# A change to a kernel

A Trainium2 kernel in Tile. Each change is traced through the code before it is run; then its result is given, and at the end why.

## The inputs

From the reference program:

~~~python
D_MODEL = 1024
BATCH = 1
SEQ = 512
DEPTH = 1
HEAD_DIM = 64
BLOCK = 128
EPS = 1e-6
NEG_INF = -1e30
SWA_Q_HEADS = 8
SWA_KV_HEADS = 2
SWA_WINDOW = 128
DIL_PATTERNS = ((128, 1), (512, 4), (2048, 16))
N_DIL = 3
DIL_HEADS = 4
SSM_GROUP = 16
SSM_GROUPS = 32
SSM_WIDTH = SSM_GROUP * SSM_GROUPS
SSM_STATE = 64
DT_MIN = 1e-3
DT_MAX = 1e-1
N_BRANCH = 3
FFN_DIM = 2816
CONV_WIDTH = 3
A_Q = SWA_Q_HEADS * HEAD_DIM
A_KV = SWA_KV_HEADS * HEAD_DIM
B_Q = N_DIL * DIL_HEADS * HEAD_DIM
B_KV = DIL_HEADS * HEAD_DIM
GATE_W = N_BRANCH * D_MODEL
IN_SPLITS = (A_Q, A_KV, A_KV, B_Q, B_KV, B_KV, SSM_WIDTH, GATE_W)
IN_WIDTH = A_Q + 2 * A_KV + B_Q + 2 * B_KV + SSM_WIDTH + GATE_W
kernel_name = "hybrid_swa_dilated_s5_gated_block"
~~~

The reference program's inputs, by name, type and shape:

~~~text
x: float32 [1, 512, 1024]
norm_mix: float32 [1, 1024]
w_in: float32 [1, 1024, 5632]
attn_sinks: float32 [1, 8]
ssm_lambda_re: float32 [1, 32, 64]
ssm_lambda_im: float32 [1, 32, 64]
ssm_log_dt: float32 [1, 32]
ssm_b_re: float32 [1, 32, 64, 16]
ssm_b_im: float32 [1, 32, 64, 16]
ssm_c_re: float32 [1, 32, 16, 64]
ssm_c_im: float32 [1, 32, 16, 64]
ssm_d: float32 [1, 512]
w_glu: float32 [1, 512, 512]
b_glu: float32 [1, 512]
w_branch_a: float32 [1, 512, 1024]
w_branch_b: float32 [1, 256, 1024]
w_branch_c: float32 [1, 512, 1024]
w_out: float32 [1, 1024, 1024]
norm_ffn: float32 [1, 1024]
w_up: float32 [1, 1024, 5632]
conv_w: float32 [1, 3, 5632]
conv_b: float32 [1, 5632]
w_down: float32 [1, 2816, 1024]
norm_final: float32 [1024]
~~~

## The kernel

This version passes the check below. Parts that the changes do not touch are left out, as marked.

~~~python
import math
from contextlib import ExitStack
import concourse.bass as bass
import concourse.tile as tile
from concourse import mybir
from concourse._compat import with_exitstack
from concourse.masks import make_identity
F32 = mybir.dt.float32
F32R = mybir.dt.float32r
I32 = mybir.dt.int32
AF = mybir.ActivationFunctionType
ALU = mybir.AluOpType
AX = mybir.AxisListType
NWARM = 32
AUX_FIRST = (20, 33, 35)
T = 512
DM = 1024
KD = DM // 128
NT = T // 128
FF = 2816
NF = FF // 128
EPS = 1e-6
NEG = -1e30
SCALE = 0.125
C_QA, C_KA, C_VA, C_QD, C_KD, C_VD, C_U, C_G = 0, 512, 640, 768, 1536, 1792, 2048, 2560
# ... lines 26 to 32 left out
):
    nc = tc.nc
    V, S, G, PE, SY = nc.vector, nc.scalar, nc.gpsimd, nc.tensor, nc.sync
    ctx.enter_context(tc.manual_schedule())
    const = ctx.enter_context(tc.tile_pool(name="const", bufs=1))
    st = ctx.enter_context(tc.tile_pool(name="st", bufs=4))
    hp_ = ctx.enter_context(tc.tile_pool(name="hT", bufs=1))
    yp = ctx.enter_context(tc.tile_pool(name="y8k", bufs=3))
    sl = ctx.enter_context(tc.tile_pool(name="sl", bufs=46))
    dr = ctx.enter_context(tc.tile_pool(name="dr", bufs=2, space=bass.MemoryType.DRAM))
    psp = ctx.enter_context(tc.tile_pool(name="psp", bufs=2, space=bass.MemoryType.PSUM))
    PSB = {"mm": 2, "sc": 2, "pt": 2, "o": 2}
    def slot(shape, dt=F32, name="s"):
        return sl.tile(shape, dt, tag="s", name=name)
    def y8(shape, dt=F32, name="y"):
        return yp.tile(shape, dt, tag="y8", name=name)
    def bank(tag, shape=(128, 512), name=None):
        return psp.tile(list(shape), F32, tag=tag, bufs=PSB[tag], name=name or tag)
    def cst(shape, name, dt=F32):
        return const.tile(shape, dt, name=name)
    def copy_act(o, i, scale=None):
        if scale is None:
            S.activation(o, i, AF.Copy)
        else:
            S.activation(o, i, AF.Copy, scale=scale)
    class Chunk:
        def __init__(self, loads, pieces):
            self.loads, self.defs, self.p = loads, pieces, {}
            self.own = pieces[0][2] is not None
        def load(self):
            self.raw = st.tile([128, 2048], F32, tag="raw", bufs=2, name="raw")
            for dst, src in self.loads:
                SY.dma_start(dst(self.raw), src)
        def split(self, i, hi_eng=None, lo_eng=None):
            shape, pairs, mk = self.defs[i]
            hi, lo = (mk or piece)(shape, "whi"), (mk or piece)(shape, "wlo")
            for view, src in pairs:
                r = src(self.raw)
                if hi_eng is None:
                    copy_act(view(hi), r)
                else:
                    hi_eng.tensor_copy(view(hi), r)
                (lo_eng or V).tensor_tensor(view(lo), r, view(hi).bitcast(F32), op=ALU.subtract)
            self.p[i] = (hi, lo)
    def piece(shape, tag):
        return st.tile(shape, F32R, tag=tag, name=tag)
    def full(t):
        return t
    def cols(w, c0, nl=1):
        def v(r):
            return r[:, :].rearrange("p (k n) -> p k n", n=256)
        wv = w.rearrange("(k p) n -> p k n", p=128)
        n = KD // nl
        c = Chunk([(lambda r, i=i: v(r)[:, i * n:i * n + n, :], wv[:, i * n:i * n + n, c0:c0 + 256])
                   for i in range(nl)],
                  [([128, 4, 256], [(lambda t: t[:, :, :], lambda r, i=i: v(r)[:, 4 * i:4 * i + 4, :])], None)
                   for i in range(2)])
        c.get = lambda k, a: tuple(t[:, k % 4, a * 128:a * 128 + 128] for t in c.p[k // 4])
        return c
    def qcols(w, cc):
        def v(r):
            return r[:, :].rearrange("p (k g n) -> p k g n", g=2, n=128)
        def src(r, i, j):
            return v(r)[:, 4 * i:4 * i + 4].rearrange("p k g (j d) -> p k j g d", j=2)[:, :, j, :, :]
        loads = []
        for g in range(2):
            c0 = C_QA + g * 256 + cc * 128
            loads.append((lambda r, g=g: v(r)[:, :, g, :],
                          w.rearrange("(k p) n -> p k n", p=128)[:, :, c0:c0 + 128]))
        c = Chunk(loads, [([128, 4, 2, 2, 64],
# ... lines 103 to 106 left out
    def rows(nk, n, loads):
        pc = 1024 // nk
        def v(r):
            return r[:, :].rearrange("p (k n) -> p k n", n=n)
        c = Chunk([(lambda r, d=d: d(v(r)), s) for d, s in loads],
                  [([128, nk, pc], [(lambda t: t[:, :, :], lambda r, i=i: v(r)[:, :, i * pc:(i + 1) * pc])], None)
                   for i in range(n // pc)])
        def get(k, a):
            o = a * 128 % pc
            return tuple(t[:, k, o:o + 128] for t in c.p[a * 128 // pc])
        c.get = get
        return c
    def krows(w, k0, nk, c0, mk=None):
        def v(r):
            return r[:, 0:nk * 512].rearrange("p (k n) -> p k n", n=512)
        c = Chunk([(v, w.rearrange("(k p) n -> p k n", p=128)[:, k0:k0 + nk, c0:c0 + 512])],
                  [([128, 2, 512], [(lambda t: t[:, :, :], lambda r, i=i: v(r)[:, 2 * i:2 * i + 2, :])], None)
                   for i in range(nk // 2)] if mk is None else
                  [([128, 1, 512], [(lambda t: t[:, :, :], lambda r, i=i: v(r)[:, i:i + 1, :])], mk)
                   for i in range(nk)])
        n = 2 if mk is None else 1
        c.get = lambda k: tuple(t[:, k % n, :] for t in c.p[k // n])
        return c
    def mm3(ps, w, xh, xl, first, last):
        wh, wl = w
        PE.matmul(ps, wh, xh, start=first, stop=False)
        PE.matmul(ps, wh, xl, start=False, stop=False)
        PE.matmul(ps, wl, xh, start=False, stop=last)
    def mm3m(ps, xh, xl, w, first, last):
        wh, wl = w
        PE.matmul(ps, xh, wh, start=first, stop=False)
        PE.matmul(ps, xh, wl, start=False, stop=False)
        PE.matmul(ps, xl, wh, start=False, stop=last)
    def tile_mm(ps, w, c, nk, act, o=slice(0, T)):
        for k in range(nk):
            xh, xl = act(k)
            mm3(ps[:, o], w.get(k, c), xh[:, o], xl[:, o], k == 0, k == nk - 1)
# ... lines 144 to 147 left out
    def add(chunk, fn):
        units.append((chunk, fn))
        return len(units) - 1
    def before(u, *fns):
        plan.setdefault(u, []).extend(fns)
    def run(first, live):
        order, start, last = [], [], {}
        for u, (c, _) in enumerate(units):
            if id(c) not in last:
                order.append(c)
                start.append(u)
            last[id(c)] = u
        state = {"loaded": 1, "live": live}
        done = [0] * len(order)
        done[0] = len(first.defs)
        def load_to(n):
            while state["loaded"] < min(n, len(order)):
                order[state["loaded"]].load()
                state["loaded"] += 1
# ... lines 167 to 204 left out
    def emit(fn):
        if deferring[0]:
            queue.append(fn)
        else:
            fn()
    def pump(n):
        for _ in range(min(n, len(queue))):
            queue.pop(0)()
    def ts(o, i, s1, op0, s2=None, op1=None):
        if op1 is None:
            emit(lambda: V.tensor_scalar(o, i, s1, None, op0=op0))
        else:
            emit(lambda: V.tensor_scalar(o, i, s1, s2, op0=op0, op1=op1))
        return o
    def stt(o, a, s, b, op0, op1):
        emit(lambda: V.scalar_tensor_tensor(o, a, s, b, op0=op0, op1=op1))
        return o
    def tt(o, a, b, op, eng=None):
        emit(lambda: (eng or V).tensor_tensor(o, a, b, op=op))
        return o
    mhalf, epsv = cst([128, 1], "mhalf"), cst([128, 1], "epsv")
    V.memset(mhalf, -0.5)
    V.memset(epsv, EPS)
    warm = cst([128, 1], "warm")
    S.activation(warm, mhalf, AF.Tanh)
# ... lines 230 to 232 left out
    def load_x(t):
        SY.dma_start(xa[t // 2][:, t % 2, :], x[0, t * 128:(t + 1) * 128, :])
# ... lines 235 to 261 left out
    sink = cst([128, 8], "sink")
    SY.dma_start(sink, attn_sinks.to_broadcast([128, 8]))
    hT = [hp_.tile([128, KD, T], F32R, tag=n, name=n) for n in ("hTh", "hTl")]
    stat = cst([128, 32], "stat")
    def rstd_of(dst, ss):
        V.tensor_scalar(dst, ss, 1.0 / DM, EPS, op0=ALU.mult, op1=ALU.add)
        G.tensor_tensor(dst, dst, mhalf.to_broadcast(list(dst.shape)), op=ALU.pow)
    def to_hT(pair, xs, gcol, dst, tags, hook=lambda: None):
        for kk in range(KD // 2):
# ... lines 271 to 276 left out
            for k in (2 * kk, 2 * kk + 1):
                S.activation(dst[0][:, k, o], pb[:, k % 2, :], AF.Copy, scale=gcol[:, k:k + 1])
            for k in (2 * kk, 2 * kk + 1):
                V.scalar_tensor_tensor(dst[1][:, k, o], pb[:, k % 2, :], gcol[:, k:k + 1],
# ... lines 281 to 285 left out
    def square1(t):
        junk = st.tile([128, DM], F32, tag="whi", name="junk")
        S.activation(junk, xa[t // 2][:, t % 2, :], AF.Square, accum_out=stat[:, t:t + 1])
    def rstd1(t):
        rstd_of(stat[:, 4 + t:5 + t], stat[:, t:t + 1])
    def scale1(t):
        xv, rs = xa[t // 2][:, t % 2, :], stat[:, 4 + t:5 + t]
        if t % 2 == 0:
            V.tensor_scalar(xv, xv, rs, None, op0=ALU.mult)
        else:
            copy_act(xv[:, 512:], xv[:, 512:], scale=rs)
            V.tensor_scalar(xv[:, :512], xv[:, :512], rs, None, op0=ALU.mult)
    def trans1(pair, hook=lambda: None):
        to_hT(pair, [lambda k, i=i: xa[pair][:, i, k * 128:(k + 1) * 128] for i in range(2)], vcol[:, 0:8], hT,
              ("pt", "sc", "pt", "sc"), hook)
    def h_act(k):
        return hT[0][:, k, :], hT[1][:, k, :]
# ... lines 303 to 305 left out
    def u_first(c):
        for a in range(2):
            ups[c, a] = bank("mm" if c == 0 else "o")
        half = KD // 2
        for kind, ks in ((0, range(KD)), (2, range(half)), (1, range(KD)), (2, range(half, KD))):
            for a in range(2):
                for k in ks:
                    w, xa_ = cu[c].get(k, a)[kind // 2], h_act(k)[kind % 2]
                    PE.matmul(ups[c, a][:, P0_], w, xa_[:, P0_], start=kind == 0 and k == 0,
                              stop=kind == 2 and k == KD - 1)
    def u_second(c):
        if c == 0:
            uT[0] = y8([128, 4, T], name="uT")
        for a in range(2):
            tile_mm(ups[c, a], cu[c], a, KD, h_act, P1_)
            copy_act(uT[0][:, 2 * c + a, :], ups[c, a])
# ... lines 322 to 327 left out
    def masks_pool():
        G.memset(maskA, 0.0)
        G.memset(maskB, 0.0)
        for m_, strict in ((maskA, 1), (maskB, 0)):
            G.affine_select(out=m_[:, 128:256], in_=m_[:, 128:256], pattern=[[-1, 128]], base=0,
                            channel_multiplier=1, compare_op=ALU.is_ge, fill=NEG)
            G.affine_select(out=m_[:, 0:128], in_=m_[:, 0:128], pattern=[[1, 128]], base=-strict,
                            channel_multiplier=-1, compare_op=ALU.is_ge, fill=NEG)
    def masks_dve():
        V.tensor_reduce(mod4, ident[:, :].rearrange("p (a b) -> p b a", b=4), axis=AX.X, op=ALU.add)
        V.tensor_scalar(mod4, mod4, -1.0, -NEG, op0=ALU.add, op1=ALU.mult)
        V.tensor_tensor(mask2[:, :].rearrange("p (a b) -> p a b", b=4),
                        maskB[:, 128:256].rearrange("p (a b) -> p a b", b=4),
                        mod4[:, None, :].to_broadcast([128, 32, 4]), op=ALU.min)
        V.tensor_scalar(nsink, sink, -1.0, None, op0=ALU.mult)
        V.tensor_reduce(i32, ident[:, :].rearrange("p (b c) -> p c b", c=32), axis=AX.X, op=ALU.add)
    cnt = [0]
    def tiny(n=16, dt=F32):
        cnt[0] += 1
        return cst([128, n], f"t{cnt[0]}", dt)[:, :]
    MUL, ADD, SUB = ALU.mult, ALU.add, ALU.subtract
    MAGIC = 12582912.0
    ex = [tiny() for _ in range(4)]
    exi = tiny(dt=I32)
    def exact_exp(o, i):
        c, k, r, p = ex
        ts(c, i, -87.0, ALU.max, 88.0, ALU.min)
        ts(k, c, 1.0 / math.log(2.0), MUL, MAGIC, ADD)
        ts(k, k, MAGIC, SUB)
        stt(r, k, -0.693359375, c, MUL, ADD)
        stt(r, k, 2.12194440e-4, r, MUL, ADD)
        ts(p, r, 1.0 / 5040.0, MUL)
        for f in (720.0, 120.0, 24.0, 6.0, 2.0, 1.0):
            stt(p, p, 1.0 / f, r, ADD, MUL)
        ts(exi, k, 127.0, ADD, 8388608.0, MUL)
        return stt(o, p, 1.0, exi.bitcast(F32), ADD, MUL)
    def exact_sincos(sn, cs, th):
        k, r, r2, s = ex
        ts(k, th, 2.0 / math.pi, MUL, MAGIC, ADD)
        ts(k, k, MAGIC, SUB)
        stt(r, k, -1.5703125, th, MUL, ADD)
        stt(r, k, -4.837512969970703125e-4, r, MUL, ADD)
        stt(r, k, -7.549789948768648e-8, r, MUL, ADD)
        tt(r2, r, r, MUL)
        ts(s, r2, -1.9515295891e-4, MUL)
        stt(s, s, 8.3321608736e-3, r2, ADD, MUL)
        stt(s, s, -1.6666654611e-1, r2, ADD, MUL)
        stt(s, s, 1.0, r, ADD, MUL)
        c = ts(tiny(), r2, 2.443315711809948e-5, MUL)
        stt(c, c, -1.388731625493765e-3, r2, ADD, MUL)
        stt(c, c, 4.166664568298827e-2, r2, ADD, MUL)
        stt(c, c, -0.5, r2, ADD, MUL)
        ts(c, c, 1.0, ADD)
        f = ts(tiny(), k, 0.25, MUL, -0.375, ADD)
        ts(f, f, MAGIC, ADD)
        ts(f, f, MAGIC, SUB)
        q = stt(tiny(), f, -4.0, k, MUL, ADD)
        e1, e2, e3 = (ts(tiny(), q, float(v), ALU.is_equal) for v in (1, 2, 3))
        odd = tt(tiny(), e1, e3, ADD)
        even = ts(tiny(), odd, -1.0, MUL, 1.0, ADD)
        sg = tt(tiny(), e2, e3, ADD)
        ts(sg, sg, -2.0, MUL, 1.0, ADD)
        cg = tt(tiny(), e1, e2, ADD)
        ts(cg, cg, -2.0, MUL, 1.0, ADD)
        a, b = tt(tiny(), s, even, MUL), tt(tiny(), c, odd, MUL)
        tt(a, a, b, ADD)
        tt(sn, a, sg, MUL)
        a, b = tt(tiny(), c, even, MUL), tt(tiny(), s, odd, MUL)
        tt(a, a, b, ADD)
        tt(cs, a, cg, MUL)
    def cmul(o, a, b, t, eng=None):
        tt(t[0], a[0], b[0], MUL, eng)
        tt(t[1], a[1], b[1], MUL, eng)
        tt(t[2], a[0], b[1], MUL, eng)
        tt(t[3], a[1], b[0], MUL, eng)
        tt(o[0], t[0], t[1], SUB, eng)
        tt(o[1], t[2], t[3], ADD, eng)
    pcol = cst([128, 48], "pcol")
    lr, li, ld, dcol = pcol[:, 0:16], pcol[:, 16:32], pcol[:, 32:48], vcol2[:, 32:48]
    dt_, mag, sn, cs, ar, ai, fr, fi, mag4 = (tiny() for _ in range(9))
    W, Vw, V0, V0b, DI, eb, ea = [], [], [], [], [], [], []
    def bc(v):
        return v[:, :, None].to_broadcast([128, 16, 16])
    def ssm_cols():
        pp = bank("o")
        PE.transpose(pp[:, 0:48], prow, ident[0:48, 0:48])
        V.tensor_copy(pcol, pp[:, 0:48])
    def ssm_cols2():
        pp = bank("sc")
        PE.transpose(pp[:, 0:48], vrow2, ident[0:48, 0:48])
        V.tensor_copy(vcol2, pp[:, 0:48])
        V.tensor_scalar(bglu_h, vcol2[:, 8:12], 0.5, None, op0=ALU.mult)
    def ssm_scalars():
        deferring[0] = True
        exact_exp(dt_, ld)
        exact_exp(mag, tt(tiny(), lr, dt_, MUL))
        exact_sincos(sn, cs, tt(tiny(), li, dt_, MUL))
        tt(ar, mag, cs, MUL)
        tt(ai, mag, sn, MUL)
        nr = ts(tiny(), ar, -1.0, ADD)
        den = tt(tiny(), lr, lr, MUL)
        tmp = tt(tiny(), li, li, MUL)
        tt(den, den, tmp, ADD)
        emit(lambda: V.reciprocal(den, den))
        tt(fr, nr, lr, MUL)
        tt(fi, ai, lr, MUL)
        tt(tmp, ai, li, MUL)
        tt(fr, fr, tmp, ADD)
        tt(fr, fr, den, MUL)
        tmp2 = tt(tiny(), nr, li, MUL)
        tt(fi, fi, tmp2, SUB)
        tt(fi, fi, den, MUL)
        tt(mag4, mag, mag, MUL)
        tt(mag4, mag4, mag4, MUL)
        deferring[0] = False
    def ssm_phase():
        ct = [tiny() for _ in range(4)]
        def csq(a):
            o = (tiny(), tiny())
            cmul(o, a, a, ct, G)
            return o
        pw = [csq(csq((cs, sn)))]
        for _ in range(6):
            pw.append(csq(pw[-1]))
        te, ta = slot([128, 2, 16, 16], name="eb"), slot([128, 2, 16, 8], name="ea")
        tc_ = slot([128, 4, 16, 8], name="esc")
        eb.extend(te[:, i] for i in range(2))
        ea.extend(ta[:, i] for i in range(2))
        for tab, lv, p0 in ((eb, 4, 0), (ea, 3, 4)):
            G.memset(tab[0][:, :, 0:1], 1.0)
            G.memset(tab[1][:, :, 0:1], 0.0)
            for l in range(lv):
                n = 1 << l
                p = [v[:, :, None].to_broadcast([128, 16, n]) for v in pw[p0 + l]]
                cmul([tab[i][:, :, n:2 * n] for i in range(2)], [tab[i][:, :, 0:n] for i in range(2)], p,
                     [tc_[:, i, :, 0:n] for i in range(4)], G)
    wt = []
    def ssm_b():
        deferring[0] = True
        W.append(y8([128, 2, 4, 16, 16], name="W"))
        wt.extend(slot([128, 2, 16, 16], name="wt") for _ in range(2))
        cmul([W[0][:, i, 3] for i in range(2)], [b[:, :, :] for b in braw], [bc(fr), bc(fi)],
             [t[:, i] for t in wt for i in range(2)])
        for tau in (2, 1, 0):
            cmul([W[0][:, i, tau] for i in range(2)], [W[0][:, i, tau + 1] for i in range(2)], [bc(ar), bc(ai)],
                 [t[:, i] for t in wt for i in range(2)])
        deferring[0] = False
    def ssm_c():
        v0 = slot([128, 2, 16, 16], name="V0")
        for i in range(2):
            pb = bank("pt")
            for a in range(4):
                PE.transpose(pb[:, a * 128:(a + 1) * 128], craw[i][:, a].rearrange("r d p -> r (d p)"), ident)
            pbv = pb[:, :].rearrange("p (q g h) -> p q g h", g=2, h=16)
            for g in range(2):
                copy_act(v0[64 * g:64 * g + 64, i], pbv[64 * g:64 * g + 64, :, g, :])
        V0.extend(v0[:, i] for i in range(2))
        DI.append(slot([128, 16, 32], name="DI"))
        tt(DI[0], i32[:, None, :].to_broadcast([128, 16, 32]), dcol[:, :, None].to_broadcast([128, 16, 32]), MUL)
        for i in range(2):
            for g in range(2):
                p = slice(64 * g, 64 * g + 64)
                copy_act(V0b[i][p, :, g, :], V0[i][p], scale=None if i == 0 else -1.0)
    def ssm_cpow():
        Vw.append(y8([128, 2, 4, 16, 16], name="Vw"))
        vt = [slot([128, 2, 16, 16], name="vt") for _ in range(2)]
        prev = V0
        for k in range(4):
            nxt = [Vw[0][:, i, k] for i in range(2)]
            cmul(nxt, prev, [bc(ar), bc(ai)], [t[:, i] for t in vt for i in range(2)], G)
            prev = nxt
            if k in (2, 3):
                yield
    INJ, OB, TZ, US, BDs = {}, {}, {}, {}, []
    def expand(dst, src, j, scale=None):
        for g in range(2):
            p = slice(64 * g, 64 * g + 64)
            copy_act(dst[p, :, :, g, :], src[p].rearrange("p k (t j) h -> p t k j h", j=4)[:, :, :, j, :], scale=scale)
    def ssm_bd(j):
        for i in range(2):
            expand(BDs[j % 2][i], W[0][:, i], j)
        US[j] = slot([128, 4, 128], name="us")
        for tau in range(4):
            V.tensor_copy(US[j][32 * tau:32 * tau + 32],
                          uT[0][32 * j:32 * j + 32].rearrange("p t (c a) -> p t c a", a=4)[:, :, :, tau])
    def ssm_inj(j):
        bd = BDs[j % 2]
        INJ[j] = [slot([128, 4, 128], name="inj") for _ in range(2)]
        for i in range(2):
            pb = bank("pt")
            for t in range(4):
                PE.transpose(pb[:, t * 128:(t + 1) * 128],
                             bd[i][:, t].rearrange("p k g h -> p (k g h)"), ident)
            copy_act(INJ[j][i][:, :, :], pb[:, :].rearrange("p (t c) -> p t c", t=4))
        pk = bank("o", (128, 4, 32))
        for t in range(4):
            for i in range(2):
                PE.matmul(pk[:, t, :], bd[i][:, t].rearrange("p k g h -> p (k g h)"),
                          V0b[i][:, 4 * t + j].rearrange("p g h -> p (g h)"), start=(i == 0), stop=(i == 1))
        tz = TZ[j]
        for ti in range(4):
            for to in range(ti + 1, 4):
                b = 3 - (to - ti)
                copy_act(tz[32 * ti:32 * ti + 32, :, to, :], pk[32 * b:32 * b + 32, :, :])
        for ti in range(4):
            tt(tz[32 * ti:32 * ti + 32, :, ti, :], pk[96:128, :, :],
               DI[0][96:128].rearrange("p (t j) c -> p t j c", j=4)[:, :, j, :], ADD)
    def ssm_ob(j):
        for i in range(2):
            expand(OB[j][i], Vw[0][:, i], j, None if i == 0 else -1.0)
    yS = []
    Es, Xs, A4s = {}, {}, {}
    def ssm_e(j):
        def v(tab):
            return tab.rearrange("p (t j) b -> p t j b", j=4)[:, :, j, :]
        b = [v(t)[:, :, None, :].to_broadcast([128, 4, 8, 16]) for t in eb]
        a = [v(t)[:, :, :, None].to_broadcast([128, 4, 8, 16]) for t in ea]
        E = [slot([128, 4, 8, 16], name="E") for _ in range(2)]
        t0 = slot([128, 4, 8, 16], name="et")
        tt(E[0], b[0], a[0], MUL, G)
        tt(t0, b[1], a[1], MUL, G)
        tt(E[0], E[0], t0, SUB, G)
        tt(E[1], b[0], a[1], MUL, G)
        tt(t0, b[1], a[0], MUL, G)
        tt(E[1], E[1], t0, ADD, G)
        Es[j] = [e[:, :, :, :].rearrange("p t a b -> p (t a b)") for e in E]
        A4s[j] = slot([128, 4, 128], name="a4")
        V.tensor_copy(A4s[j], mag4.rearrange("p (t j) -> p t j", j=4)[:, :, j:j + 1].to_broadcast([128, 4, 128]))
        V.memset(A4s[j][:, :, 0:1], 0.0)
    def ssm_m1(j):
        Er, Ei = Es.pop(j)
        s = []
        inj = INJ.pop(j)
        for i in range(2):
            pb = bank("sc", (128, 4, 128))
            for t in range(4):
                PE.matmul(pb[:, t, :], inj[i][:, t, :], US[j][:, t, :], start=True, stop=True)
            s.append(pb[:, :, :].rearrange("p t c -> p (t c)"))
        a, b, zr, zi = (slot([128, 512], name="z")[:, :] for _ in range(4))
        tt(zr, s[0], Er, MUL)
        tt(a, s[1], Ei, MUL)
        tt(zi, s[1], Er, MUL)
        tt(b, s[0], Ei, MUL)
        tt(zr, zr, a, ADD, G)
        tt(zi, zi, b, SUB, G)
        a4 = A4s.pop(j)[:, :, :].rearrange("p t c -> p (t c)")
        V.tensor_tensor_scan(a, a4, zr, 0.0, op0=MUL, op1=ADD)
        V.tensor_tensor_scan(b, a4, zi, 0.0, op0=MUL, op1=ADD)
        X = [slot([128, 4, 128], name="X") for _ in range(2)]
        x3 = slot([128, 512], name="xt")[:, :]
        def sh(v):
            return v.rearrange("p (t c) -> p t c", c=128)[:, :, 0:127]
        for i in range(2):
            G.memset(X[i][:, :, 0:1], 0.0)
        tt(zr, a, Er, MUL)
        tt(x3, b, Ei, MUL)
        tt(X[0][:, :, 1:128], sh(zr), sh(x3), SUB, G)
        tt(zi, a, Ei, MUL)
        tt(b, b, Er, MUL)
        tt(X[1][:, :, 1:128], sh(zi), sh(b), ADD, G)
        Xs[j] = X
    def ssm_m2(j):
        if not yS:
            yS.append(y8([128, 4, T], name="yS"))
        X, tz, us, ob = Xs.pop(j), TZ.pop(j), US.pop(j), OB.pop(j)
        py = bank("o", (128, 4, 128))
        for t in range(4):
            PE.matmul(py[:, t, :], tz[:, t].rearrange("p a b -> p (a b)"), us[:, t, :], start=True, stop=False)
            for i in range(2):
                PE.matmul(py[:, t, :], ob[i][:, t].rearrange("p k g h -> p (k g h)"), X[i][:, t, :],
                          start=False, stop=(i == 1))
        for tau in range(4):
            o = yS[0][32 * j:32 * j + 32].rearrange("p t (c a) -> p t c a", a=4)[:, :, :, tau]
            if tau % 2:
                V.tensor_copy(o, py[32 * tau:32 * tau + 32])
            else:
                copy_act(o, py[32 * tau:32 * tau + 32])
    def to_nat(src, name, strided=False):
        pb = bank("pt")
        v = src[:, :].rearrange("p (i r) -> p r i", r=4) if strided else src[:, :].rearrange("p (b i) -> p b i", b=4)
        for b in range(4):
            PE.transpose(pb[:, b * 128:(b + 1) * 128], v[:, b, :], ident)
        o = slot([128, 4, 128], name=name)
        copy_act(o, pb[:, :].rearrange("p (b c) -> p b c", b=4))
        return o
    proj = {}
    def proj_unit(chunk, a, key):
        def fn():
            ps = bank("mm")
            tile_mm(ps, chunk, a, KD, h_act)
            proj[key] = slot([128, T], name="pj")
            copy_act(proj[key], ps)
        return add(chunk, fn)
    ya = []
    VA = []
    def attn_a(i):
        nk = 1 if i == 0 else 2
        k0 = 0 if i == 0 else (i - 1) * 128
        mx, nm, l, es = (cst([128, 8], f"{n}{i}") for n in ("mxA", "nmA", "lA", "esA"))
        kA = proj["kA"]
        P = {}
        for jp in range(2):
            pb = [bank("sc", (128, 2, 256)) for _ in range(2)]
            for a in range(2):
                for g in range(2):
                    p = slice(64 * g, 64 * g + 64)
                    PE.matmul(pb[g][:, a, 0:nk * 128], proj["qA", 2 * jp + a][p, i * 128:i * 128 + 128],
                              kA[p, k0:k0 + nk * 128], start=True, stop=True)
            for g in range(2):
                sm = slot([128, 2, 256], name="smA")
                for a in range(2):
                    h = g * 4 + 2 * jp + a
                    P[h] = sm[:, a, 0:nk * 128]
                    V.tensor_tensor_reduce(out=P[h], in0=pb[g][:, a, 0:nk * 128],
                                           in1=maskA[:, 256 - nk * 128:256], scale=1.0, scalar=-3e38,
                                           op0=ADD, op1=ALU.max, accum_out=mx[:, h:h + 1])
            if jp == 0:
# ... lines 645 to 648 left out
        for h in range(8):
            S.activation(P[h], P[h], AF.Exp, bias=nm[:, h:h + 1], scale=SCALE, accum_out=l[:, h:h + 1])
        tt(l, l, es, ADD)
        V.reciprocal(l, l)
# ... lines 653 to 658 left out
        for kb in range(nk):
            pTs = []
            for g in range(2):
# ... lines 662 to 665 left out
                copy_act(pT, pb)
                pTs.append(pT)
            yield
            for g in range(2):
                PE.matmul(po[64 * g:64 * g + 64, :], VA[0][:, k0 // 128 + kb, 64 * g:64 * g + 64], pTs[g],
                          start=(kb == 0), stop=(kb == nk - 1), skip_group_check=True)
        pov = po[:, :].rearrange("p (j q) -> p j q", j=4)
        o = slice(i * 128, i * 128 + 128)
        copy_act(ya[0][:, :, o], pov)
        tt(ya[1][:, :, o], pov, ya[0][:, :, o].bitcast(F32), SUB)
        yield
    zh, zl, yc = {}, {}, []
    GC = math.sqrt(2.0 / math.pi)
    def gelu(t):
        y = yS[0][:, t, :]
        a = slot([128, T], name="ge")
        S.activation(a, y, AF.Square, scale=math.sqrt(0.044715))
        stt(a, a, 1.0, y, ADD, MUL)
        yield
        S.activation(a, a, AF.Tanh, scale=GC)
        stt(y, a, 1.0, y, ADD, MUL)
        yield
        zh[t], zl[t] = slot([128, T], F32R, name="zh"), slot([128, T], F32R, name="zl")
        copy_act(zh[t], y)
        tt(zl[t], y, zh[t][:, :].bitcast(F32), SUB)
        yield
    def glu_unit(chunk, t):
        def fn():
            if not yc:
                yc.extend(y8([128, 4, T], F32R, name=f"yc{i}") for i in range(2))
            ps = bank("mm")
            tile_mm(ps, chunk, t, 4, lambda k: (zh[k], zl[k]))
            a = slot([128, T], name="gl")
            S.activation(a, ps, AF.Tanh, bias=bglu_h[:, t:t + 1], scale=0.25)
            stt(a, a, 1.0, yS[0][:, t, :], ADD, MUL)
            copy_act(yc[0][:, t, :], a, scale=0.25)
            stt(yc[1][:, t, :], a, 0.25, yc[0][:, t, :].bitcast(F32), MUL, SUB)
        return add(chunk, fn)
    yb = {}
    VB = {}
    def r4(v):
        return v.rearrange("p (i r) -> p r i", r=4)
    def attn_b(hp):
        mx, nm, l = (cst([128, 3, 4, 2], f"{n}{hp}") for n in ("mxB", "nmB", "lB"))
        kB = proj["kB", hp]
        P0 = {}
        for ip in range(2):
            pb = [bank("sc", (128, 2, 256)) for _ in range(2)]
            for a in range(2):
                i = 2 * ip + a
                nk, k0 = (1, 0) if i == 0 else (2, (i - 1) * 128)
                for e in range(2):
                    p = slice(64 * e, 64 * e + 64)
                    PE.matmul(pb[e][:, a, 0:nk * 128], proj["qB", 0, hp][p, i * 128:i * 128 + 128],
                              kB[p, k0:k0 + nk * 128], start=True, stop=True)
            for e in range(2):
                sm = slot([128, 2, 256], name="smB0")
                for a in range(2):
# ... lines 724 to 726 left out
                    V.tensor_tensor_reduce(out=P0[i, e], in0=pb[e][:, a, 0:nk * 128],
                                           in1=maskB[:, 256 - nk * 128:256], scale=1.0, scalar=-3e38,
                                           op0=ADD, op1=ALU.max, accum_out=mx[:, 0, i, e:e + 1])
            if ip == 0:
# ... lines 731 to 733 left out
        for i in range(4):
            for e in range(2):
                v = P0[i, e]
                S.activation(v, v, AF.Exp, bias=nm[:, 0, i, e:e + 1], scale=SCALE, accum_out=l[:, 0, i, e:e + 1])
        nl = cst([128, 4, 2, 2], f"nlB{hp}")
        V.tensor_copy(nl[:, :, 0, :], nm[:, 0])
        V.tensor_copy(nl[:, :, 1, :], l[:, 0])
        d1 = dr.tile([T, 4], F32, tag="d1", name="d1")
        nlp = cst([128, 4, 2, 2], f"nlpB{hp}")
        SQ = G
# ... lines 744 to 749 left out
        for g in (1, 2):
            mk = maskB[:, 128:256] if g == 1 else mask2[:, :]
            pb = [bank("sc", (128, 4, 128)) for _ in range(2)]
            for r in range(4):
                for e in range(2):
                    p = slice(64 * e, 64 * e + 64)
                    PE.matmul(pb[e][:, r, :], r4(proj["qB", g, hp][p, :])[:, r, :], r4(kB[p, :])[:, r, :],
                              start=True, stop=True)
            for e in range(2):
                sm = slot([128, 4, 128], name="smB1")
                for r in range(4):
                    V.tensor_tensor_reduce(out=sm[:, r, :], in0=pb[e][:, r, :], in1=mk, scale=1.0, scalar=-3e38,
                                           op0=ADD, op1=ALU.max, accum_out=mx[:, g, r, e:e + 1])
                P12[g, e] = sm
            ts(nmf[:, g, :], mxf[:, g, :], -SCALE, MUL)
            for e in range(2):
                for r in range(4):
                    v = P12[g, e][:, r, :]
                    S.activation(v, v, AF.Exp, bias=nm[:, g, r, e:e + 1], scale=SCALE,
                                 accum_out=l[:, g, r, e:e + 1])
            yield
# ... lines 771 to 777 left out
        ew = cst([128, 3, 8], f"ewB{hp}")
        tt(ew, mn[:, None, :].to_broadcast([128, 3, 8]), nf, SUB)
        S.activation(ew, ew, AF.Exp)
        tt(lf, lf, ew, MUL)
        tt(mn, lf[:, 0, :], lf[:, 1, :], ADD)
        tt(mn, mn, lf[:, 2, :], ADD)
        V.reciprocal(mn, mn)
        tt(ew, ew, mn[:, None, :].to_broadcast([128, 3, 8]), MUL)
        d2 = dr.tile([T, 2], F32, tag="d2", name="d2")
        SQ.dma_start(d2[:, :].rearrange("(i r) e -> i (r e)", r=4), ew[:, 0, :])
# ... lines 788 to 801 left out
        for e in range(2):
# ... lines 803 to 806 left out
            copy_act(pT, pb)
            pTs.append(pT)
        for i in range(4):
            for e in range(2):
# ... lines 811 to 814 left out
        for r in range(4):
            for e in range(2):
                PE.matmul(r4(po[64 * e:64 * e + 64, :])[:, r, :], VB[hp][1][:, r, 64 * e:64 * e + 64],
                          pTs[e][:, r * 128:(r + 1) * 128], start=(r == 0), stop=False, skip_group_check=True)
        for kb in range(2):
            pTs = []
            first = 1 if kb == 0 else 0
            for e in range(2):
# ... lines 823 to 827 left out
                copy_act(pT[:, first * 128:], pb[:, first * 128:])
                pTs.append(pT)
            yield
            for i in range(first, 4):
                for e in range(2):
                    vb = i - 1 if kb == 0 else i
                    PE.matmul(po[64 * e:64 * e + 64, i * 128:(i + 1) * 128],
                              VB[hp][0][:, vb, 64 * e:64 * e + 64], pTs[e][:, i * 128:(i + 1) * 128],
                              start=False, stop=(kb == 1 and i == 3), skip_group_check=True)
        yb[hp] = [slot([128, T], F32R, name="yb") for _ in range(2)]
        copy_act(yb[hp][0], po)
        tt(yb[hp][1], po, yb[hp][0][:, :].bitcast(F32), SUB)
        yield
    m, th = {}, {}
    def gate_unit(chunk, a, b, d):
        def fn():
            ps = bank("mm")
            tile_mm(ps, chunk, a, KD, h_act)
            t = slot([128, T], name="th")
            S.activation(t, ps, AF.Tanh, scale=0.5)
            if b == 0:
                m[d] = t
            else:
                th[b, d] = t
        return add(chunk, fn)
    def gate_chunks(b):
        return [cols(w_in[0], C_G + b * DM + c * 256) for c in range(4)]
# ... lines 855 to 871 left out
    def mix(d):
        mh[d], ml[d] = slot([128, T], F32R, name="mh"), slot([128, T], F32R, name="ml")
        copy_act(mh[d], m[d], scale=0.5)
        stt(ml[d], m[d], 0.5, mh[d][:, :].bitcast(F32), MUL, SUB)
    def branch_units(nk, loads, act, b):
        n = 2048 // nk
        us_ = []
        for c in range(DM // n):
            ch = rows(nk, n, loads(c * n, n))
            for a in range(n // 128):
                us_.append(branch_unit(ch, a, nk, act, b, c * (n // 128) + a))
        return us_
    x1 = []
# ... lines 885 to 888 left out
    def h2_act(k):
        return h2[0][:, k, :], h2[1][:, k, :]
    def residual(t, half, ps, sq):
        o = slice(half * 512, half * 512 + 512)
        v = x1[t // 2][:, t % 2, o]
        tt(v, v, ps, ADD)
        S.activation(ps, v, AF.Square, accum_out=sq[:, half * 4 + t:half * 4 + t + 1])
    def rms(t, sq):
        r = sq[:, 8 + t:9 + t]
        tt(r, sq[:, t:t + 1], sq[:, 4 + t:5 + t], ADD)
        rstd_of(r, r)
        return r
# ... lines 901 to 926 left out
    def norm2(pair, tags):
        if not h2:
            h2.extend(hp_.tile([128, KD, T], F32R, tag=n, name=n + "2") for n in ("hTh", "hTl"))
        to_hT(pair, [lambda k, x_=xs[2 * pair + i]: x_[k // 4][:, k % 4 * 128:k % 4 * 128 + 128] for i in range(2)],
              vcol2[:, 0:8], h2, tags)
    cpar = cst([128, 4, NF * 2], "cpar")
    cws = []
    def conv_load():
        for i in range(2):
            cws.append(slot([88, 128], name="cw"))
            for a in range(2):
                k = 2 * i + a
                src = conv_w[0, k] if k < 3 else conv_b[0]
                SY.dma_start(cws[i][44 * a:44 * a + 44, :], src.rearrange("(k p) -> k p", p=128))
    def conv_params():
        for i in range(2):
            pb = bank("pt")
            PE.transpose(pb[:, 0:88], cws[i], ident[0:88, 0:88])
            V.tensor_copy(cpar[:, 2 * i:2 * i + 2, :].rearrange("p a k -> p (a k)"), pb[:, 0:88])
    def conv(dst, ps, f):
        S.activation(dst, ps, AF.Identity, bias=cpar[:, 3, f:f + 1], scale=cpar[:, 2, f:f + 1])
        stt(dst[:, 1:T], ps[:, 0:T - 1], cpar[:, 1, f:f + 1], dst[:, 1:T], MUL, ADD)
        stt(dst[:, 2:T], ps[:, 0:T - 2], cpar[:, 0, f:f + 1], dst[:, 2:T], MUL, ADD)
    gh, gl, cc = {}, {}, []
    fps = {}
    def up_use(c, a, val):
        ps = fps.pop((c, a, val))
        if not cc:
            cc.append(y8([128, 4, T], name="cc"))
        f = 2 * c + a
        g, v = cc[0][:, a, :], cc[0][:, 2 + a, :]
        if not val:
            conv(g, ps, f)
            later.append(lambda: S.activation(g, g, AF.Silu))
            return
        conv(v, ps, NF + f)
        def product():
            tt(v, v, g, MUL)
            gh[f], gl[f] = slot([128, T], F32R, name="gh"), slot([128, T], F32R, name="gl")
            copy_act(gh[f], v)
            later.append(lambda: tt(gl[f], v, gh[f][:, :].bitcast(F32), SUB))
        later.append(product)
    def up_unit(chunk, c, a, val, o, tag):
        def fn():
            if o.start == 0:
                fps[c, a, val] = bank(tag, name="up")
            tile_mm(fps[c, a, val], chunk, a, KD, h2_act, o)
            if o.stop == T:
                up_use(c, a, val)
        return fn
    gfin = []
    def load_gfin():
        gfin.append(hp_.tile([128, DM], F32, tag="hTh", name="gfin"))
        SY.dma_start(gfin[0], norm_final[None, :].to_broadcast([128, DM]))
    DTAG = (("sc", "sc", "pt", "pt"), ("mm", "mm", "o", "o"))
    def down_unit(chunk, half, k0, n):
        def fn():
# ... lines 984 to 997 left out
            for t, k, c in order:
# ... lines 999 to 1006 left out
                mm3m(ps, gh[kk][:, o], gl[kk][:, o], w, starts, stops)
                if not stops:
                    continue
                if kk < NF - 1:
                    y = x1[t // 2][:, t % 2, 512:1024]
                    tt(y, y, ps, ADD)
                    continue
                if half == 0:
                    residual(t, half, acc[t], fss)
                    row = x1[t // 2][:, t % 2, whole]
                    stt(fss[:, 8 + t:9 + t], fss[:, t:t + 1], 1.0 / DM, epsv, MUL, ADD)
                    tt(row, row, gfin[0][:, whole], MUL, G)
                    continue
                y, oc = x1[t // 2][:, t % 2, 512 + c.start:512 + c.stop], cc[0][:, t, c]
                ss = fss[:, 4 + t:5 + t] if c.start == 0 else fss[:, 12:13]
                tt(y, y, ps, ADD)
                S.activation(ps, y, AF.Square, accum_out=ss)
                for f in rest[:1] if final and t == NT - 1 else rest[:]:
                    rest.remove(f)
                    f()
                tt(oc, y, gfin[0][:, 512 + c.start:512 + c.stop], MUL, G if t < NT - 2 else V)
                parts.append(ss)
                if c.stop == 512:
                    for ss in parts:
                        ms = fss[:, 8 + t:9 + t]
                        stt(ms, ss, 1.0 / DM, ms, MUL, ADD)
                    parts.clear()
                    finish(t)
        return fn
    parts, rest = [], []
    def finish(t):
        ms, row, y = fss[:, 8 + t:9 + t], x1[t // 2][:, t % 2, 0:512], cc[0][:, t, :]
        G.tensor_tensor(ms, ms, mhalf, op=ALU.pow)
        def first():
            copy_act(row, row, scale=ms)
            SY.dma_start(out[0, t * 128:(t + 1) * 128, 0:512], row)
        def second():
            ts(y, y, ms, MUL)
            SY.dma_start(out[0, t * 128:(t + 1) * 128, 512:1024], y)
        rest.extend((first, second))
        if t == NT - 1:
            first()
            second()
        elif t < NT - 2:
            rest.pop(0)()
    wup = bank("o", name="wup")
    for i in range(NWARM):
        PE.transpose(wup[:, 0:128], ident, ident)
    masks_pool()
    for i in range(2):
        V0b.append(slot([128, 16, 2, 16], name="V0b"))
        G.memset(V0b[i], 0.0)
    for j in range(2):
        BDs.append([slot([128, 4, 4, 2, 16], name="bd") for _ in range(2)])
        for i in range(2):
            G.memset(BDs[j][i], 0.0)
    pv = bank("o")
    PE.transpose(pv[:, 0:8], vrow, ident[0:8, 0:8])
    square1(0)
    rstd1(0)
    scale1(0)
    square1(1)
    rstd1(1)
    cu[0].split(0, V, G)
    scale1(1)
    V.tensor_copy(vcol, pv[:, 0:8])
    cu[0].split(1, V, G)
    ssm_scalars()
    trans1(0)
    V.tensor_copy(prow[32:48, :].rearrange("q (g p) -> q g p", g=2), lrow[32:48, :, None].to_broadcast([16, 2, 64]))
    for t in (2, 3):
        square1(t)
        rstd1(t)
        scale1(t)
    u_first(0)
    V.tensor_copy(vrow2[32:48, :].rearrange("q (b c) -> q b c", b=4), drow[32:48, None, :].to_broadcast([16, 4, 32]))
    cu[1].split(0, V, G)
    cu[1].split(1, V, G)
    ssm_cols()
    trans1(1, lambda: pump(2))
    for j in range(4):
        OB[j] = [slot([128, 4, 4, 2, 16], name="ob") for _ in range(2)]
        TZ[j] = slot([128, 4, 4, 32], name="tz")
        for t in (*OB[j], TZ[j]):
            G.memset(t, 0.0)
    masks_dve()
    u_first(1)
    ssm_cols2()
    ssm_c()
    pump(36)
    u_second(0)
    add(cu[1], lambda: u_second(1))
    for c in range(2):
        ch = qcols(w_in[0], c)
        for a in range(2):
            proj_unit(ch, a, ("qA", 2 * c + a))
    ch = cols(w_in[0], C_KA)
    proj_unit(ch, 0, "kA")
    proj_unit(ch, 1, "vA")
    for c, ch in enumerate(gate_chunks(0)):
        for a in range(2):
            gate_unit(ch, a, 0, 2 * c + a)
    for c0, key in ((C_KD, lambda a: ("kB", a)), (C_QD, lambda a: ("qB", 0, a)), (C_VD, lambda a: ("vB", a)),
                    (C_QD + 256, lambda a: ("qB", 1, a)), (C_QD + 512, lambda a: ("qB", 2, a))):
        ch = cols(w_in[0], c0)
        for a in range(2):
            proj_unit(ch, a, key(a))
    def loads_a(c0, n):
        v = w_branch_a[0].rearrange("(g j d) n -> g d j n", g=2, j=4)
        return [(lambda r, g=g: r[64 * g:64 * g + 64, :, :], v[g][:, :, c0:c0 + n]) for g in range(2)]
    branch_units(4, loads_a, lambda k: (ya[0][:, k, :], ya[1][:, k, :]), 0)
    for c, ch in enumerate(gate_chunks(1)):
        for a in range(2):
            gate_unit(ch, a, 1, 2 * c + a)
    gc = gate_chunks(2)
    for c, ch in enumerate(gc[:2]):
        for a in range(2):
            gate_unit(ch, a, 2, 2 * c + a)
    ch = rows(4, 512, [(lambda r: r, w_glu[0].rearrange("(k p) n -> p k n", p=128))])
    for t in range(4):
        glu_unit(ch, t)
    wb = w_branch_b[0].rearrange("(k p) n -> p k n", p=128)
    branch_units(2, lambda c0, n: [(lambda r: r, wb[:, :, c0:c0 + n])], lambda k: (yb[k][0], yb[k][1]), 1)
    for c, ch in enumerate(gc[2:]):
        for a in range(2):
            gate_unit(ch, a, 2, 4 + 2 * c + a)
    wc = w_branch_c[0].rearrange("(k p) n -> p k n", p=128)
    branch_units(4, lambda c0, n: [(lambda r: r, wc[:, :, c0:c0 + n])],
                 lambda k: (yc[0][:, k, :], yc[1][:, k, :]), 2)
    u_out = len(units)
    mk = lambda shape, tag: slot(shape, F32R, name="wo")
    ko = [krows(w_out[0], 4 * (i % 2), 4, 512 * (i // 2), mk if i < 2 else None) for i in range(4)]
    for pair, half, last in ((0, 0, False), (0, 1, True), (1, 1, False), (1, 0, True)):
        for ci in range(2):
            add(ko[2 * half + ci], out_unit(ko[2 * half + ci], pair, half, ci, last))
    for u, i, n in ((63, 0, 1), (64, 0, 2), (65, 0, 3), (66, 0, 4), (66, 1, 1), (67, 1, 2), (68, 1, 3), (69, 1, 4),
                    (69, 2, 1), (70, 2, 2), (71, 3, 1), (72, 3, 2)):
        early.setdefault(u, []).append((ko[i], n))
    u_up = len(units)
    for c in range(NF // 2):
        cg, cv = cols(w_up[0], c * 256), cols(w_up[0], FF + c * 256)
        for o in ((P0_, P1_) if c == 0 else (slice(0, T),)):
            for val, ch in enumerate((cg, cv)):
                for a in range(2):
                    add(ch, up_unit(ch, c, a, val, o, ("mm", "o")[val]))
    u_down = len(units)
    for half in range(2):
        k0 = 0
        for n in (2, 4, 4, 4, 4, 4):
            ch = krows(w_down[0], k0, n, half * 512)
            add(ch, down_unit(ch, half, k0, n))
            k0 += n
    def st_(g):
        return lambda: next(g)
    CP = ssm_cpow()
    A = [attn_a(i) for i in range(4)]
    B = [attn_b(i) for i in range(2)]
    before(0, lambda: pump(99), ssm_b, lambda: pump(6), ssm_phase)
    before(1, lambda: pump(9))
    before(2, lambda: pump(9))
    before(3, lambda: ssm_bd(0))
    before(4, lambda: ssm_inj(0), lambda: ssm_bd(1), lambda: ssm_e(0), st_(CP))
    before(5, lambda: ssm_inj(1), lambda: ssm_bd(2))
    before(6, lambda: ssm_inj(2), lambda: ssm_bd(3), lambda: ssm_m1(0), st_(CP), lambda: ssm_e(1))
    before(7, lambda: ssm_inj(3), st_(A[0]))
    before(8, lambda: VA.append(to_nat(proj["vA"], "VA")), lambda: ssm_ob(0), st_(A[0]))
    before(9, lambda: ssm_m2(0), lambda: ssm_ob(1), lambda: ssm_m1(1), lambda: ssm_e(2))
    before(10, lambda: ssm_ob(2), st_(A[0]), st_(A[1]))
    before(11, lambda: ssm_ob(3), st_(A[0]), st_(A[1]))
    before(12, lambda: ssm_m2(1), lambda: ssm_m1(2), lambda: ssm_e(3))
    before(13, st_(A[1]), st_(A[2]))
    before(14, st_(A[1]), st_(A[2]))
    before(15, st_(A[1]), lambda: ssm_m2(2), lambda: ssm_m1(3))
    before(16, st_(A[2]), st_(A[3]))
    before(17, st_(A[2]), st_(A[3]))
    before(18, st_(A[2]), lambda: ssm_m2(3))
    before(19, st_(A[3]))
    before(20, st_(A[3]), lambda: VB.setdefault(0, [to_nat(proj["vB", 0], "VB0")]))
    before(21, st_(A[3]), lambda: VB[0].append(to_nat(proj["vB", 0], "VB1", True)))
    before(22, lambda: VB.setdefault(1, [to_nat(proj["vB", 1], "VB0")]))
    before(23, lambda: VB[1].append(to_nat(proj["vB", 1], "VB1", True)))
    for u, h in ((25, 0), (26, 0), (28, 0), (30, 0), (31, 1), (32, 1), (33, 0), (34, 1), (35, 0), (36, 0), (36, 1),
                 (37, 0), (38, 0), (39, 1), (41, 1), (42, 1), (43, 1), (44, 1)):
        before(u, st_(B[h]))
    for t in range(4):
        g = gelu(t)
        for i in range(3):
            before(37 + t + i, st_(g))
    before(27, conv_load)
    before(30, conv_params)
    before(u_out + 2, lambda: S.activation(warm, mhalf, AF.Silu))
    before(u_out + 5, lambda: norm2(0, ("pt", "o", "pt", "o")))
    before(u_up + 2, lambda: norm2(1, ("pt", "sc", "pt", "sc")))
    before(u_down + 1, load_gfin)
    run(cu[1], 2)
_INS = ['x', 'norm_mix', 'w_in', 'attn_sinks', 'ssm_lambda_re', 'ssm_lambda_im', 'ssm_log_dt', 'ssm_b_re',
        'ssm_b_im', 'ssm_c_re', 'ssm_c_im', 'ssm_d', 'w_glu', 'b_glu', 'w_branch_a', 'w_branch_b', 'w_branch_c',
        'w_out', 'norm_ffn', 'w_up', 'conv_w', 'conv_b', 'w_down', 'norm_final']
_OUTS = [((1, 512, 1024), 'float32')]
def kernel(**inputs):
    import numpy as _np
    import concourse.bacc as _bacc
    import concourse.tile as _tile
    from concourse import mybir as _mybir
    from concourse.bass_utils import run_bass_kernel_spmd as _run
    nc = _bacc.Bacc("TRN2", target_bir_lowering=False, num_devices=1)
    arrays, args = {}, []
    for name in _INS:
        a = _np.ascontiguousarray(inputs[name])
        arrays[f"in_{name}_dram"] = a
        args.append(nc.dram_tensor(f"in_{name}_dram", a.shape, _mybir.dt.from_np(a.dtype), kind="ExternalInput").ap())
    for i, (shape, dtype) in enumerate(_OUTS):
        dt = _mybir.dt.from_np(_np.dtype(dtype))
        args.append(nc.dram_tensor(f"out_{i}_dram", shape, dt, kind="ExternalOutput").ap())
    with _tile.TileContext(nc) as tc:
        hybrid_block(tc, *args)
    r = _run(nc, [arrays], core_ids=[0])
    return r.results[0]["out_0_dram"]
~~~

## The check

Each version is built for the chip and then run in the instruction-level simulator with its race detector on. The run must end, and the outputs must be finite and agree with the reference within bounds. A version can fail by a data race, a semaphore race, a deadlock, NaN or inf, wrong values, a read of memory that it has not written, or a refusal by the build. The simulator fills memory that was never written with NaN and refuses most reads of bytes that still belong to an earlier tile. Tile gives a tile its slot at its first write; tiles of one tag take their slots in the order in which the code first writes them, while other ready work may be reordered; a deadlock over slots is found when the kernel is built.

## Change 1, to the kernel above

~~~diff
--- before.py
+++ after.py
@@ -404,7 +404,9 @@
         tt(o[1], t[2], t[3], ADD, eng)
     pcol = cst([128, 48], "pcol")
     lr, li, ld, dcol = pcol[:, 0:16], pcol[:, 16:32], pcol[:, 32:48], vcol2[:, 32:48]
-    dt_, mag, sn, cs, ar, ai, fr, fi, mag4 = (tiny() for _ in range(9))
+    dt_, mag, ar, ai, fr, fi, mag4 = (tiny() for _ in range(7))
+    cssn = tiny(32)
+    cs, sn = cssn[:, 0:16], cssn[:, 16:32]
     W, Vw, V0, V0b, DI, eb, ea = [], [], [], [], [], [], []
     def bc(v):
         return v[:, :, None].to_broadcast([128, 16, 16])
@@ -441,14 +443,18 @@
         tt(mag4, mag4, mag4, MUL)
         deferring[0] = False
     def ssm_phase():
-        ct = [tiny() for _ in range(4)]
+        ct, sq = tiny(), tiny(32)
         def csq(a):
-            o = (tiny(), tiny())
-            cmul(o, a, a, ct, G)
+            o = tiny(32)
+            tt(sq, a, a, MUL, G)
+            tt(ct, a[:, 0:16], a[:, 16:32], MUL, G)
+            tt(o[:, 0:16], sq[:, 0:16], sq[:, 16:32], SUB, G)
+            tt(o[:, 16:32], ct, ct, ADD, G)
             return o
-        pw = [csq(csq((cs, sn)))]
+        pk = [csq(csq(cssn))]
         for _ in range(6):
-            pw.append(csq(pw[-1]))
+            pk.append(csq(pk[-1]))
+        pw = [(v[:, 0:16], v[:, 16:32]) for v in pk]
         te, ta = slot([128, 2, 16, 16], name="eb"), slot([128, 2, 16, 8], name="ea")
         tc_ = slot([128, 4, 16, 8], name="esc")
         eb.extend(te[:, i] for i in range(2))
@@ -1049,6 +1055,13 @@
             second()
         elif t < NT - 2:
             rest.pop(0)()
+    for j in range(4):
+        OB[j] = [slot([128, 4, 4, 2, 16], name="ob") for _ in range(2)]
+        TZ[j] = slot([128, 4, 4, 32], name="tz")
+        for t in OB[j]:
+            V.memset(t, 0.0)
+        S.activation(TZ[j][:, :, :, :].rearrange("p a b c -> p (a b c)"), epsv.to_broadcast([128, 512]), AF.Copy,
+                     scale=0.0)
     wup = bank("o", name="wup")
     for i in range(NWARM):
         PE.transpose(wup[:, 0:128], ident, ident)
@@ -1084,11 +1097,6 @@
     cu[1].split(1, V, G)
     ssm_cols()
     trans1(1, lambda: pump(2))
-    for j in range(4):
-        OB[j] = [slot([128, 4, 4, 2, 16], name="ob") for _ in range(2)]
-        TZ[j] = slot([128, 4, 4, 32], name="tz")
-        for t in (*OB[j], TZ[j]):
-            G.memset(t, 0.0)
     masks_dve()
     u_first(1)
     ssm_cols2()
@@ -1167,22 +1175,22 @@
     before(3, lambda: ssm_bd(0))
     before(4, lambda: ssm_inj(0), lambda: ssm_bd(1), lambda: ssm_e(0), st_(CP))
     before(5, lambda: ssm_inj(1), lambda: ssm_bd(2))
-    before(6, lambda: ssm_inj(2), lambda: ssm_bd(3), lambda: ssm_m1(0), st_(CP), lambda: ssm_e(1))
+    before(6, lambda: ssm_inj(2), lambda: ssm_bd(3), st_(CP))
     before(7, lambda: ssm_inj(3), st_(A[0]))
     before(8, lambda: VA.append(to_nat(proj["vA"], "VA")), lambda: ssm_ob(0), st_(A[0]))
-    before(9, lambda: ssm_m2(0), lambda: ssm_ob(1), lambda: ssm_m1(1), lambda: ssm_e(2))
+    before(9, lambda: ssm_m1(0), lambda: ssm_ob(1), lambda: ssm_e(1))
     before(10, lambda: ssm_ob(2), st_(A[0]), st_(A[1]))
     before(11, lambda: ssm_ob(3), st_(A[0]), st_(A[1]))
-    before(12, lambda: ssm_m2(1), lambda: ssm_m1(2), lambda: ssm_e(3))
+    before(12, lambda: ssm_m2(0), lambda: ssm_m1(1), lambda: ssm_e(2))
     before(13, st_(A[1]), st_(A[2]))
     before(14, st_(A[1]), st_(A[2]))
-    before(15, st_(A[1]), lambda: ssm_m2(2), lambda: ssm_m1(3))
+    before(15, st_(A[1]), lambda: ssm_m2(1), lambda: ssm_m1(2), lambda: ssm_e(3))
     before(16, st_(A[2]), st_(A[3]))
     before(17, st_(A[2]), st_(A[3]))
-    before(18, st_(A[2]), lambda: ssm_m2(3))
+    before(18, st_(A[2]), lambda: ssm_m2(2), lambda: ssm_m1(3))
     before(19, st_(A[3]))
     before(20, st_(A[3]), lambda: VB.setdefault(0, [to_nat(proj["vB", 0], "VB0")]))
-    before(21, st_(A[3]), lambda: VB[0].append(to_nat(proj["vB", 0], "VB1", True)))
+    before(21, st_(A[3]), lambda: VB[0].append(to_nat(proj["vB", 0], "VB1", True)), lambda: ssm_m2(3))
     before(22, lambda: VB.setdefault(1, [to_nat(proj["vB", 1], "VB0")]))
     before(23, lambda: VB[1].append(to_nat(proj["vB", 1], "VB1", True)))
     for u, h in ((25, 0), (26, 0), (28, 0), (30, 0), (31, 1), (32, 1), (33, 0), (34, 1), (35, 0), (36, 0), (36, 1),
~~~

### Trace

1. The diff, in its order.
 a. `cs` and `sn` become the halves of one `cssn = tiny(32)` in const. Seven `tiny()` stay separate.
 b. `ssm_phase`: `csq` works on packed [128, 32] tiles with `sq` (32) and `ct` (16), all on G. `pw` is rebuilt as pairs of slices.
 c. The `OB`/`TZ` block (12 tiles of tag "s") moves ahead of `wup`. `OB` is zeroed by V, `TZ` by an S activation with scale 0.0.
 d. The old G.memset block goes.
 e. In the plan, `m1(j)` moves to units 9, 12, 15, 18, and `m2(j)` to 12, 15, 18, 21. `e(1..3)` moves to 9, 12, 15.

2. Packed trig. `exact_sincos(sn, cs, ...)` writes `tt(sn, a, sg, MUL)` into columns 16:32 and `tt(cs, a, cg, MUL)` into 0:16. Are both halves written before `csq(cssn)` reads all 32? The writes are queued in `ssm_scalars`. `before(0, lambda: pump(99), ssm_b, ...)` drains the queue ahead of `ssm_phase`. The queue holds far fewer than 99 entries by then, since `trans1(1, ...)` and `pump(36)` have already taken many. If more were left, `ar` and `mag4` would also be late in the old code. An estimate: `exact_exp` is 13 ops, twice; `exact_sincos` is about 36; the rest about 20. The total is near 82, under 99. The halves are written first.

3. Arithmetic of `csq`. `sq` = (c², s²), and `o[:, 0:16]` = c² − s². `ct` = c·s, and `o[:, 16:32]` = ct + ct. The old form computed a0·a1 twice and added, giving the same bits. `pk` has 1 + 6 = 7 entries. The reads are `pw[p0 + l]`: p0 = 0 with l 0..3, and p0 = 4 with l 0..2, so the last index is 6. Each `v` is a [128, 16] slice and still accepts `v[:, :, None].to_broadcast([128, 16, n])`.

4. Engine rules for the packed form. All operands are fp32 in SBUF on G, with no PSUM. `sq` and `ct` are reused by successive calls on G. Each Q7 core works on its own 16 partitions, and every op here reads the partitions it writes, so no core reads another's output. Tile adds the waits on overlapping bytes. `deferring[0]` is False when `ssm_phase` runs, because `ssm_b` resets it at its end. Const space: two 16-wide tiles become one 32-wide, and the scratch shrinks from 4×16 to 48 columns. No growth.

5. The moved zeroing. Names: `OB` and `TZ` come from `INJ, OB, TZ, US, BDs = {}, {}, {}, {}, []`, above the new place. `epsv` was written by `V.memset(epsv, EPS)` near the top. The activation input is [128, 512] broadcast from [128, 1], and the output is 4·4·32 = 512 columns, so the shapes match. 1e-6 × 0.0 is 0, not NaN. Is Copy with an immediate scale already a form in use? `copy_act(mh[d], m[d], scale=0.5)` uses it. The Trainium skill's ScalarE page says copy is a filler function in every table set, so no table is missing. Each tile of `OB[j]` is 4·4·2·16 = 512 fp32, one slot.

6. Who needs those zeros? `ssm_ob(j)` writes only the diagonal blocks `dst[p, :, :, g, :]` for one g per partition half. `ssm_inj(j)` writes the blocks with to ≥ ti. Both run in later units, and nothing else writes those tiles. The old G.memset order carried these write-after-write edges, which Tile now draws from V and S.

7. Dataflow of the new plan.
 - `m1(0)` at 9 needs `INJ[0]`, `US[0]` and `Es[0]`, from units 3 and 4.
 - `m1(1)` at 12 needs `e(1)` at 9 and `inj(1)` at 5.
 - `m1(2)` at 15 needs `e(2)` at 12. `m1(3)` at 18 needs `e(3)` at 15.
 - `m2(j)` at 12, 15, 18, 21 needs `Xs[j]` from the step before and `OB[j]` from units 8 to 11.
 Every `pop` finds its key. `gelu` first reads `yS` at 37, after 21.

8. Could longer lives exhaust the 46 slots of tag "s"? The old peak first, in `m1(0)` at unit 6. OB/TZ 12, INJ0..2 6, US 4, E and a4 3, V0b/BD/DI 5, eb/ea 2, vt 2, qA/kA 5 make 39. INJ0 frees 2, z adds 4, a4 frees 1, X and xt add 3: 43. So at most three unprinted live tiles exist there.

9. The new count. After before(6): 12+6+4+3+5+2+5 = 37. `vA` makes 38, and INJ3 at 7 makes 40. V0b, BD and DI then end (−5): 35. `attn_a(0)` adds two `smA` at 7 and two at 8, and gates add one per unit. `VA` replaces `vA`. At before(9): 35+4+2 = 41. `m1(0)`: −2 (INJ0) +4 (z) = 43, −1 (a4) +2 (X) +1 (xt) = 45. After it 38, `e(1)` peaks at 42 and settles at 41. The 45 is 2 above the old peak of 43.

10. Middle and late. Unit 9 gives 42. At 10, two `pT` (allocation not printed, taken as slots) make 44, P's four leave for 40, A[1] adds 2, and the gate makes 43. At 11: −2 +2 +1 = 44. At 12, `m2(0)` frees OB 2, TZ, US and X 2, giving 38. `m1(1)` reaches 42, and `e(2)` settles at 38, then the gate makes 39. At 13: pT +2, A[2] +2, gate +1 = 44. At 14: 44, then 40, 42, 43. At 15: −2, −6, then `m1(2)` peaks at 39. At 18, qA and kA have ended and the count is in the thirties. No point exceeds 45, so one hidden long-lived tile still fits. Parts of `attn_a` are left out, and its unseen slots cannot be counted.

11. Tag y8, 3 slots of 8 KiB. `uT` and `W` end with `ssm_bd(3)` at 6, and `Vw` ends with `ssm_ob(3)` at 11. `yS` is now first written at 12 instead of 9. If `ya` (allocation not printed) also uses y8, its two tiles come at 11, where A[0] finishes, and take the slots of `uT` and `W`. `yS` then takes that of `Vw`. `ssm_ob(3)` stands ahead of both in `before(11, ...)`. No cycle.

12. PSUM. Can `m2` find both "o" banks held by an open `po`? A[1] (10, 11, 13, 14, 15) closes `po` before `m2(1)`, since `st_(A[1])` stands first in unit 15. The same holds at 18 for A[2] and at 21 for A[3]. No `po` is open at 12. `m1` takes two "sc" banks whose earlier readers are already issued; `m1(0)` follows A[0]'s second step. Groups in `py` and `pb` are unchanged: one after another in disjoint columns.

13. Early slots. OB/TZ add 12 ahead of `wup`, beside V0b 2, BD 4 and the raw loads. That is roughly 20 to 26 of 46, below later levels.

14. Weighing. No certain fault appears. The riskiest spot is slot pressure at `m1(0)` in unit 9, which closes at 45 against `bufs=46`. The riskiest new access is the 32-wide read of `cssn`, closed by `pump(99)`. The residual doubt lies in the unprinted slots of `attn_a`. The forecast is a pass.

Verdict before the run: it passes the check (chance of passing: 86 in 100).

### Result

The version passed the check. It also gave the right result on a Trainium2 chip.

## Why change 1 passed

A near version deadlocked:

~~~text
DeadlockException: Deadlock detected!
Tile yS_1574 (needed by I-1588, InstActivation from kernel.py::55) is waiting for a slot of tag 'y8' of pool 'y8k' (bufs=3); all of that tag's slots are held by Vw_995, ya0_1432, ya1_1433.
Tile raw_1734 (needed by I-1735, InstDMACopy from kernel.py::65) is waiting for a slot of tag 'raw' (without tag= or offset=, a tile's tag is its name) of pool 'st' (bufs=2); all of that tag's slots are held by raw_1430, raw_1572.
Tile sc_1687 (needed by I-1689, InstMatmult from kernel.py::640) is waiting for a slot of tag 'sc' (without tag= or offset=, a tile's tag is its name) of pool 'psp' (bufs=2); all of that tag's slots are held by sc_1592, sc_1597.
[cut]
~~~

From that version to this one:

~~~diff
--- before.py
+++ after.py
@@ -1178,11 +1178,11 @@
     before(6, lambda: ssm_inj(2), lambda: ssm_bd(3), st_(CP))
     before(7, lambda: ssm_inj(3), st_(A[0]))
-    before(8, lambda: VA.append(to_nat(proj["vA"], "VA")), st_(A[0]))
-    before(9, lambda: ssm_m1(0), lambda: ssm_e(1))
-    before(10, st_(A[0]), st_(A[1]), lambda: ssm_ob(0))
-    before(11, st_(A[0]), st_(A[1]), lambda: ssm_ob(1))
+    before(8, lambda: VA.append(to_nat(proj["vA"], "VA")), lambda: ssm_ob(0), st_(A[0]))
+    before(9, lambda: ssm_m1(0), lambda: ssm_ob(1), lambda: ssm_e(1))
+    before(10, lambda: ssm_ob(2), st_(A[0]), st_(A[1]))
+    before(11, lambda: ssm_ob(3), st_(A[0]), st_(A[1]))
     before(12, lambda: ssm_m2(0), lambda: ssm_m1(1), lambda: ssm_e(2))
-    before(13, st_(A[1]), st_(A[2]), lambda: ssm_ob(2))
-    before(14, st_(A[1]), st_(A[2]), lambda: ssm_ob(3))
+    before(13, st_(A[1]), st_(A[2]))
+    before(14, st_(A[1]), st_(A[2]))
     before(15, st_(A[1]), lambda: ssm_m2(1), lambda: ssm_m1(2), lambda: ssm_e(3))
     before(16, st_(A[2]), st_(A[3]))
~~~

The easiest place to break is tag `y8` of pool `y8k`, `bufs=3`. After `uT` and `W` end with `ssm_bd(3)` at unit 6, `ya0` and `ya1` take two slots. By the step count, `attn_a(0)` likely first writes them at unit 11; its `ya` allocation is left out. `yS` is first written by `ssm_m2(0)`, which the change moves to unit 12, so it needs the slot of `Vw`. The last reader of `Vw` is `ssm_ob(3)`. The line `before(11, lambda: ssm_ob(3), st_(A[0]), st_(A[1]))` puts that read ahead of `yS`.

The near version had `ssm_ob(2)` at unit 13 and `ssm_ob(3)` at 14. Its message says `yS_1574`, needed by an InstActivation, waits while `Vw_995`, `ya0_1432` and `ya1_1433` hold all three slots. `expand` uses `copy_act`, so the reads that would free `Vw` stood on the ScalarE queue behind the very activation that waited. The `raw_1734` and `sc_1687` waits likely follow from that block. The rule is from the message and the check's text: a tile needs a free slot at its first write. The Trainium skill's PSUM page gives strict FIFO for the ScalarE queue.

Tag "s" also fits: the printed tiles reach 45 at `ssm_m1(0)` in unit 9, against `bufs=46`.

The trace in hindsight. Step 11 decided it: it placed `ssm_ob(3)` ahead of `ya` and `yS`, and gave `yS` the slot of `Vw`. The near version's message confirms its guess that `ya` uses `y8`. Step 14 nevertheless named slot pressure in tag "s" as the riskiest spot, not this order.
Step 2 is false in "`exact_exp` is 13 ops, twice": it is 14. With 36 for `exact_sincos` and 19 others the total is 83, so "near 82" holds as an estimate, and the queue stays under 99. The recounts of 45 (unit 9), 44 (units 11, 13) and 39 (`ssm_m1(2)`) hold.
Steps 10 and 12 rested on left-out lines of `attn_a` for the `pT` slots and `po`. The pass settles that the unseen tiles fit, and the chip run gave the right result.

To carry over. When a change delays the first write of a tile in a small shared tag, list the tiles that take slots before it, and check that the last reader of the one it must replace is issued earlier on every in-order queue the two share.
